# Semaphore bundles of the attention and FFN layers rewritten as classes, and bf16 mask tables built and loaded as 16-bit words

A Trainium2 kernel in raw Bass, reviewed for correctness before it was run.

## The reference

~~~python
import jax, jax.numpy as jnp
from jax import lax
import numpy as np
D_MODEL = 1024
BATCH = 1
SEQ = 1024
DEPTH = 2
N_HEADS = 16
HEAD_DIM = 64
ROPE_THETA = 10000.0
RMS_EPS = 1e-6
NEG_INF = -1e30
BIG = 1e30
NSA_KV_GROUPS = 2
CMP_BLOCK = 32
CMP_STRIDE = 16
CMP_HIDDEN = 256
SEL_BLOCK = 64
SEL_TOP_N = 16
WINDOW = 512
NSA_Q_BLOCK = 32
DSA_KV_RANK = 256
IDX_HEADS = 8
IDX_DIM = 64
DSA_TOP_K_MAX = 256
DSA_Q_BLOCK = 128
D_FF = 2816
CONV_WIDTH = 3
NSA_Q_W = N_HEADS * HEAD_DIM
NSA_KV_W = NSA_KV_GROUPS * HEAD_DIM
NSA_IN_W = NSA_Q_W + 6 * NSA_KV_W + 3 * N_HEADS
DSA_IN_W = N_HEADS * HEAD_DIM + DSA_KV_RANK + IDX_HEADS * IDX_DIM + IDX_DIM + IDX_HEADS
N_NSA = (DEPTH + 1) // 2
N_DSA = DEPTH // 2
kernel_name = "hybrid_nsa_dsa_convffn_trunk"
def rms_norm(x, g):
    xf = x.astype(jnp.float32)
    y = xf * lax.rsqrt(jnp.mean(xf * xf, axis=-1, keepdims=True) + RMS_EPS)
    return (y * g.astype(jnp.float32)).astype(x.dtype)
def rope(x, pos):
    half = x.shape[-1] // 2
    inv = ROPE_THETA ** (-jnp.arange(half, dtype=jnp.float32) / half)
    ang = pos.astype(jnp.float32)[:, None] * inv[None, :]
    cos, sin = jnp.cos(ang), jnp.sin(ang)
    if x.ndim == 4:
        cos, sin = cos[:, None, :], sin[:, None, :]
    xf = x.astype(jnp.float32)
    x1, x2 = xf[..., :half], xf[..., half:]
    return jnp.concatenate([x1 * cos - x2 * sin, x2 * cos + x1 * sin], axis=-1).astype(x.dtype)
def masked_softmax(s, mask):
    s = jnp.where(mask, s.astype(jnp.float32), NEG_INF)
    return jnp.where(mask, jax.nn.softmax(s, axis=-1), 0.0)
def sweep_query_blocks(fn, seq, q_block):
    starts = jnp.arange(seq // q_block, dtype=jnp.int32) * q_block
    out = lax.map(fn, starts)
    nb, b, q, f = out.shape
    return out.transpose(1, 0, 2, 3).reshape(b, nb * q, f)
def nsa_mixer(h, w_in, pe_k, w1_k, w2_k, pe_v, w1_v, w2_v, w_out):
    B, S, _ = h.shape
    G, HPG, dh = NSA_KV_GROUPS, N_HEADS // NSA_KV_GROUPS, HEAD_DIM
    pos = jnp.arange(S, dtype=jnp.int32)
    proj = h @ w_in
    q, kc, vc, ks, vs, kw, vw, gate = jnp.split(
        proj, np.cumsum([NSA_Q_W] + [NSA_KV_W] * 6).tolist(), axis=-1)
    q = rope(q.reshape(B, S, N_HEADS, dh), pos).reshape(B, S, G, HPG, dh) * dh ** -0.5
    kvshape = (B, S, G, dh)
    ks = rope(ks.reshape(kvshape), pos)
    kw = rope(kw.reshape(kvshape), pos)
    vs = vs.reshape(kvshape)
    vw = vw.reshape(kvshape)
    gate = jax.nn.sigmoid(gate.astype(jnp.float32)).reshape(B, S, G, HPG, 3).astype(h.dtype)
    n_cmp = (S - CMP_BLOCK) // CMP_STRIDE + 1
    cmp_idx = np.arange(n_cmp)[:, None] * CMP_STRIDE + np.arange(CMP_BLOCK)[None, :]
    cmp_end = jnp.asarray(cmp_idx[:, -1], dtype=jnp.int32)
    def compress(xt, pe, w1, w2):
        blocks = xt[:, cmp_idx] + pe[None, None, :, None, :]
        blocks = blocks.transpose(0, 1, 3, 2, 4).reshape(B, n_cmp, G, CMP_BLOCK * dh)
        return jax.nn.gelu(blocks @ w1) @ w2
    k_cmp = rope(compress(kc.reshape(kvshape), pe_k, w1_k, w2_k), cmp_end)
    v_cmp = compress(vc.reshape(kvshape), pe_v, w1_v, w2_v)
    n_sel = S // SEL_BLOCK
    top_n = min(SEL_TOP_N, n_sel)
    ci = np.arange(n_cmp)[:, None]
    sj = np.arange(n_sel)[None, :]
    agg = jnp.asarray((ci * CMP_STRIDE <= sj * SEL_BLOCK + SEL_BLOCK - 1)
                      & (ci * CMP_STRIDE + CMP_BLOCK - 1 >= sj * SEL_BLOCK), dtype=jnp.float32)
    ks_blocks = ks.reshape(B, n_sel, SEL_BLOCK, G, dh).transpose(0, 3, 1, 2, 4)
    vs_blocks = vs.reshape(B, n_sel, SEL_BLOCK, G, dh).transpose(0, 3, 1, 2, 4)
    gather_blocks = jax.vmap(jax.vmap(lambda kb, ib: kb[ib]))
    blk = jnp.arange(n_sel, dtype=jnp.int32)
    kw_pad = jnp.pad(kw, ((0, 0), (WINDOW, 0), (0, 0), (0, 0)))
    vw_pad = jnp.pad(vw, ((0, 0), (WINDOW, 0), (0, 0), (0, 0)))
    Q = NSA_Q_BLOCK
    def block(s0):
        t = s0 + jnp.arange(Q, dtype=jnp.int32)
        qb = lax.dynamic_slice_in_dim(q, s0, Q, axis=1)
        gb = lax.dynamic_slice_in_dim(gate, s0, Q, axis=1)
        s_c = jnp.einsum('bqghd,bngd->bghqn', qb, k_cmp)
        p_c = masked_softmax(s_c, cmp_end[None, :] <= t[:, None])
        o_c = jnp.einsum('bghqn,bngd->bqghd', p_c.astype(v_cmp.dtype), v_cmp)
        imp = jnp.einsum('bghqn,nj->bgqj', p_c, agg)
        cur = t // SEL_BLOCK
        forced = (blk[None, :] == 0) | (blk[None, :] == cur[:, None]) | (blk[None, :] == cur[:, None] - 1)
        causal_blk = blk[None, :] * SEL_BLOCK <= t[:, None]
        imp = jnp.where(causal_blk, jnp.where(forced, BIG, imp), NEG_INF)
        _, sel = lax.top_k(imp, top_n)
        k_s = gather_blocks(ks_blocks, sel).reshape(B, G, Q, top_n * SEL_BLOCK, dh)
        v_s = gather_blocks(vs_blocks, sel).reshape(B, G, Q, top_n * SEL_BLOCK, dh)
        tok = (sel[..., None] * SEL_BLOCK + jnp.arange(SEL_BLOCK, dtype=jnp.int32)).reshape(
            B, G, Q, top_n * SEL_BLOCK)
        m_s = (tok <= t[None, None, :, None])[:, :, None]
        s_s = jnp.einsum('bqghd,bgqkd->bghqk', qb, k_s)
        p_s = masked_softmax(s_s, m_s)
        o_s = jnp.einsum('bghqk,bgqkd->bqghd', p_s.astype(v_s.dtype), v_s)
        k_w = lax.dynamic_slice_in_dim(kw_pad, s0, Q + WINDOW, axis=1)
        v_w = lax.dynamic_slice_in_dim(vw_pad, s0, Q + WINDOW, axis=1)
        kpos = s0 - WINDOW + jnp.arange(Q + WINDOW, dtype=jnp.int32)
        dist = t[:, None] - kpos[None, :]
        m_w = (dist >= 0) & (dist < WINDOW) & (kpos[None, :] >= 0)
        s_w = jnp.einsum('bqghd,bkgd->bghqk', qb, k_w)
        p_w = masked_softmax(s_w, m_w)
        o_w = jnp.einsum('bghqk,bkgd->bqghd', p_w.astype(v_w.dtype), v_w)
        o = gb[..., 0:1] * o_c + gb[..., 1:2] * o_s + gb[..., 2:3] * o_w
        return o.reshape(B, Q, N_HEADS * dh)
    return sweep_query_blocks(block, S, Q) @ w_out
def dsa_mixer(h, w_in, kv_norm, w_uk, w_uv, w_out):
    B, S, _ = h.shape
    dh = HEAD_DIM
    pos = jnp.arange(S, dtype=jnp.int32)
    proj = h @ w_in
    q, c, qi, ki, wi = jnp.split(
        proj, np.cumsum([N_HEADS * dh, DSA_KV_RANK, IDX_HEADS * IDX_DIM, IDX_DIM]).tolist(), axis=-1)
    q = rope(q.reshape(B, S, N_HEADS, dh), pos) * dh ** -0.5
    c = rms_norm(c, kv_norm)
    k = rope(c @ w_uk, pos)
    v = c @ w_uv
    qi = rope(qi.reshape(B, S, IDX_HEADS, IDX_DIM), pos) * IDX_DIM ** -0.5
    ki = rope(ki, pos)
    wi = wi * IDX_HEADS ** -0.5
    top_k = min(DSA_TOP_K_MAX, S // 4)
    gather_keys = jax.vmap(lambda xb, ib: xb[ib])
    Q = DSA_Q_BLOCK
    def block(s0):
        t = s0 + jnp.arange(Q, dtype=jnp.int32)
        qb = lax.dynamic_slice_in_dim(q, s0, Q, axis=1)
        qib = lax.dynamic_slice_in_dim(qi, s0, Q, axis=1)
        wib = lax.dynamic_slice_in_dim(wi, s0, Q, axis=1)
        rel = jax.nn.relu(jnp.einsum('bqhd,bsd->bqhs', qib, ki).astype(jnp.float32))
        score = jnp.einsum('bqh,bqhs->bqs', wib.astype(jnp.float32), rel)
        score = jnp.where(pos[None, :] <= t[:, None], score, NEG_INF)
        _, sel = lax.top_k(score, top_k)
        k_s = gather_keys(k, sel)
        v_s = gather_keys(v, sel)
        s = jnp.einsum('bqhd,bqkd->bhqk', qb, k_s)
        p = masked_softmax(s, (sel <= t[None, :, None])[:, None])
        o = jnp.einsum('bhqk,bqkd->bqhd', p.astype(v_s.dtype), v_s)
        return o.reshape(B, Q, N_HEADS * dh)
    return sweep_query_blocks(block, S, Q) @ w_out
def conv_ffn(h, w_up, conv_w, conv_b, w_down):
    u = h @ w_up
    u = lax.conv_general_dilated(
        u, conv_w[:, None, :], window_strides=(1,), padding=((CONV_WIDTH - 1, 0),),
        dimension_numbers=('NWC', 'WIO', 'NWC'), feature_group_count=u.shape[-1]) + conv_b
    val, gate = jnp.split(u, 2, axis=-1)
    return (jax.nn.gelu(gate) * val) @ w_down
def setup_inputs(seed: int = 0) -> dict:
    key = jax.random.key(seed)
    ks = jax.random.split(key, 20)
    dh = HEAD_DIM
    def nrm(k, shape, scale):
        return jax.random.normal(k, shape, dtype=jnp.float32) * scale
    return {
        "x": nrm(ks[0], (BATCH, SEQ, D_MODEL), 1.0),
        "norm_g": 1.0 + nrm(ks[1], (DEPTH, 4, D_MODEL), 0.02),
        "nsa_w_in": nrm(ks[2], (N_NSA, D_MODEL, NSA_IN_W), D_MODEL ** -0.5),
        "nsa_cmp_pe_k": nrm(ks[3], (N_NSA, CMP_BLOCK, dh), 0.1),
        "nsa_cmp_w1_k": nrm(ks[4], (N_NSA, CMP_BLOCK * dh, CMP_HIDDEN), (CMP_BLOCK * dh) ** -0.5),
        "nsa_cmp_w2_k": nrm(ks[5], (N_NSA, CMP_HIDDEN, dh), CMP_HIDDEN ** -0.5),
        "nsa_cmp_pe_v": nrm(ks[6], (N_NSA, CMP_BLOCK, dh), 0.1),
        "nsa_cmp_w1_v": nrm(ks[7], (N_NSA, CMP_BLOCK * dh, CMP_HIDDEN), (CMP_BLOCK * dh) ** -0.5),
        "nsa_cmp_w2_v": nrm(ks[8], (N_NSA, CMP_HIDDEN, dh), CMP_HIDDEN ** -0.5),
        "nsa_w_out": nrm(ks[9], (N_NSA, N_HEADS * dh, D_MODEL), (N_HEADS * dh) ** -0.5),
        "dsa_w_in": nrm(ks[10], (N_DSA, D_MODEL, DSA_IN_W), D_MODEL ** -0.5),
        "dsa_kv_norm": 1.0 + nrm(ks[11], (N_DSA, DSA_KV_RANK), 0.02),
        "dsa_w_uk": nrm(ks[12], (N_DSA, DSA_KV_RANK, dh), DSA_KV_RANK ** -0.5),
        "dsa_w_uv": nrm(ks[13], (N_DSA, DSA_KV_RANK, dh), DSA_KV_RANK ** -0.5),
        "dsa_w_out": nrm(ks[14], (N_DSA, N_HEADS * dh, D_MODEL), (N_HEADS * dh) ** -0.5),
        "ffn_w_up": nrm(ks[15], (DEPTH, D_MODEL, 2 * D_FF), D_MODEL ** -0.5),
        "ffn_conv_w": nrm(ks[16], (DEPTH, CONV_WIDTH, 2 * D_FF), CONV_WIDTH ** -0.5),
        "ffn_conv_b": nrm(ks[17], (DEPTH, 2 * D_FF), 0.02),
        "ffn_w_down": nrm(ks[18], (DEPTH, D_FF, D_MODEL), D_FF ** -0.5),
    }
def reference(x, norm_g, nsa_w_in, nsa_cmp_pe_k, nsa_cmp_w1_k, nsa_cmp_w2_k,
              nsa_cmp_pe_v, nsa_cmp_w1_v, nsa_cmp_w2_v, nsa_w_out,
              dsa_w_in, dsa_kv_norm, dsa_w_uk, dsa_w_uv, dsa_w_out,
              ffn_w_up, ffn_conv_w, ffn_conv_b, ffn_w_down):
    for i in range(DEPTH):
        h = rms_norm(x, norm_g[i, 0])
        if i % 2 == 0:
            j = i // 2
            y = nsa_mixer(h, nsa_w_in[j], nsa_cmp_pe_k[j], nsa_cmp_w1_k[j], nsa_cmp_w2_k[j],
                          nsa_cmp_pe_v[j], nsa_cmp_w1_v[j], nsa_cmp_w2_v[j], nsa_w_out[j])
        else:
            j = i // 2
            y = dsa_mixer(h, dsa_w_in[j], dsa_kv_norm[j], dsa_w_uk[j], dsa_w_uv[j], dsa_w_out[j])
        x = x + rms_norm(y, norm_g[i, 1])
        y = conv_ffn(rms_norm(x, norm_g[i, 2]), ffn_w_up[i], ffn_conv_w[i], ffn_conv_b[i], ffn_w_down[i])
        x = x + rms_norm(y, norm_g[i, 3])
    return x
_drawn_inputs = setup_inputs
def setup_inputs(seed=0):
    import zlib
    import numpy as np
    out = dict(_drawn_inputs(seed))
    spreads = {}
    factors = {'nsa_cmp_pe_k': 2.682, 'dsa_kv_norm': 4.97}
    for name, (base, spread) in spreads.items():
        noise = np.random.default_rng([zlib.crc32(name.encode()), seed]).standard_normal(out[name].shape)
        drawn = base * np.exp(spread * noise) if base else spread * noise
        out[name] = __import__('jax').numpy.asarray(drawn.astype(out[name].dtype))
    for name, factor in factors.items():
        out[name] = (out[name] * factor).astype(out[name].dtype)
    return out
~~~

## The kernel before

This version passed the check below.

Parts that the change does not touch are left out, as marked.

~~~python
import concourse.bass as bass
from concourse import mybir
from contextlib import ExitStack
F32 = mybir.dt.float32
F32R = mybir.dt.float32r
BF16 = mybir.dt.bfloat16
I32 = mybir.dt.int32
ALU = mybir.AluOpType
ACT = mybir.ActivationFunctionType
AX = mybir.AxisListType
P = 128
T = 1024
D = 1024
DT = D // P
HALF = 512
QT = T // P
NH = 16
DH = 64
PAIRS = NH // 2
DFF = 2816
CT_FF = DFF // P
EPS = 1e-6
NCMP = 63
TOPK = 256
MASKED = -1e30
# ... lines 26 to 95 left out
def trunk(nc, A, out, stop=99):
    ctx = ExitStack()
    with ctx:
        def semaphore(name):
            return ctx.enter_context(nc.semaphore(name))
        def sb(name, shape, dt, scope=None):
            return (scope or ctx).enter_context(nc.sbuf_tensor(name, shape, dt))
        HH = sb("HH", [P, DT, T], F32R)
        HL = sb("HL", [P, DT, T], F32R)
        WR = sb("WR", [P, 2, T], F32)
        WH = sb("WH", [P, 3, T], F32R)
        WL = sb("WL", [P, 3, T], F32R)
        COLS = sb("COLS", [P, 98], F32)
        IDENT = sb("IDENT", [P, P], F32)
        ONES = sb("ONES", [P, P], F32)
        EPSC = sb("EPSC", [P, 1], F32)
        TOUCH = sb("TOUCH", [P, 1], F32)
        TAPS = [sb(f"TAPS{n}", [P, 4, 2 * CT_FF], F32) for n in range(2)]
# ... lines 114 to 116 left out
        XT = [sb("XT_a", [P, DT, T], F32, scope)]
        XN = sb("XN", [P, QT, D], F32, scope)
        SQ = [sb("SQ_a", [P, 2, DT, HALF], F32, scope)]
        ACC = [sb("ACC_a", [P, 2, HALF], F32, scope)]
        RT = [sb("RT_a", [P, 2, HALF], F32, scope)]
        ROWS = sb("ROWS", [P, 4, P], F32, scope)
        CONV = sb("CONV", [P, 3, P], F32, scope)
        scope.close()
        N = {}
# ... lines 126 to 167 left out
        Y = []
        FF = []
        for tag in ("b", "c"):
# ... lines 171 to 179 left out
            FF.append(dict(
                U=sb("U_" + tag, [P, 2 + T], F32, inner),
                CV=sb("CV_" + tag, [P, 2, HALF], F32, inner),
                CG=sb("CG_" + tag, [P, 2, HALF], F32, inner),
                HIDH=sb("HIDH_" + tag, [P, 4, T], F32R, inner),
                HIDL=sb("HIDL_" + tag, [P, 4, T], F32R, inner)))
            inner.close()
            inner = ExitStack()
            XO = sb("XO_" + tag, [P, 2, D], F32, inner)
            inner.close()
            scope.close()
        M = {}
# ... lines 192 to 223 left out
        PS = ctx.enter_context(nc.psum_tensor("PS", [P, 8, HALF], F32))
        def bank(b):
            return PS[:, b, :]
        x_save = nc.dram_tensor("x_save", [P, DT, T], F32).ap()
        oh_save = nc.dram_tensor("oh_save", [PAIRS, P, T], F32).ap()
        ol_save = nc.dram_tensor("ol_save", [PAIRS, P, T], F32).ap()
        plan = WeightPlan()
        out_mm = semaphore("out_mm")
        out_ev = semaphore("out_ev")
        k0_mm = semaphore("k0_mm")
        c_mm = semaphore("c_mm")
        k1_mm = semaphore("k1_mm")
        i_mm = semaphore("i_mm")
        proj = [semaphore("a0_proj"), semaphore("a1_proj")]
        up_mm = [semaphore("f0_up"), semaphore("f1_up")]
        down_add = [semaphore("f0_da"), semaphore("f1_da")]
# ... lines 240 to 262 left out
        F = [ffn_plan(0)]
# ... lines 264 to 269 left out
        w_raw = [semaphore("w_raw0"), semaphore("w_raw1")]
        w_hi = semaphore("w_hi")
        w_split = semaphore("w_split")
# ... lines 273 to 309 left out
        KVN = 64
        PEK = 66
        consts = semaphore("consts")
        rows = semaphore("rows")
        x_in = [semaphore(f"x_in{t}") for t in range(QT)]
        x_tr = semaphore("x_tr")
        x_ev = [semaphore("x_ev_d"), semaphore("x_ev_a")]
        cols_tr = semaphore("cols_tr")
        cols_ev = semaphore("cols_ev")
        ready = semaphore("ready")
        n_sq = semaphore("n_sq")
        n_acc = semaphore("n_acc")
        n_sum = semaphore("n_sum")
        n_root = semaphore("n_root")
        n_rec = semaphore("n_rec")
        n_y = semaphore("n_y")
        n_x = semaphore("n_x")
        n_h = semaphore("n_h")
        n_hh = semaphore("n_hh")
        n_hl = semaphore("n_hl")
        saved = semaphore("saved")
        restored = semaphore("restored")
# ... lines 332 to 343 left out
        PASS_END = {}
        for (site, kind, hf), (k, j, g) in passes.items():
            PASS_END[k] = (n_x, 8 * (j + 1)) if kind == "post" else (n_hl, 8 * (j + 1))
        POOLED = {}
# ... lines 348 to 417 left out
        def norm_pe(pe, site):
            b = site_buf[site]
            for kind in ("post", "pre"):
                for hf in range(2):
                    if (site, kind, hf) not in passes:
                        continue
                    k, j, g = passes[site, kind, hf]
                    pe.wait_ge(n_acc, k + 1)
                    if k >= 2:
                        pe.wait_ge(n_root, k - 1)
                    nc.tensor.matmul(bank(6 + hf), ONES[:, :], ACC[b][:, hf, :], start=True,
                                     stop=True).then_inc(n_sum, 1)
        units0, steps0, uchunks0, owner0, C0 = attention_plan(("full", "near"))
        units1, steps1, uchunks1, owner1, C1 = attention_plan(("full",))
        class Layer:
            pass
        def layer(tag, B, units, steps, uchunks, owner, C, nb, infos, full, group):
            a = Layer()
            a.B, a.units, a.steps, a.uchunks, a.owner, a.C, a.nb = B, units, steps, uchunks, owner, C, nb
            a.NU = len(units)
            a.infos, a.full, a.group = infos, full, group
            a.proj = proj[0 if tag == "a0" else 1]
            for name in ("rot", "t1", "t2", "qf", "qhi", "qlo", "qk", "mx", "ex", "tp", "ph",
                         "pl", "pv", "ob", "cb", "sp", "consts"):
                setattr(a, name, semaphore(tag + "_" + name))
            return a
        A0 = layer("a0", N, units0, steps0, uchunks0, owner0, C0, 2, L0, ("KSH", "KSL", "VSH", "VSL"),
                   lambda m: m // 4)
        A1 = layer("a1", M, units1, steps1, uchunks1, owner1, C1, 1, L1, ("KDH", "KDL", "VH", "VL"),
                   lambda m: 0)
        def rotate_act(dst, src, scale=1.0):
            for q in range(4):
                o = 32 * (q ^ 1)
                last = nc.scalar.activation(dst[32 * q:32 * q + 32, :], src[o:o + 32, :], ACT.Copy,
                                            scale=scale)
            return last
        def view(t, g, *rest):
            return t[(slice(None), bass.ds(g, 1)) + rest].rearrange("p a k -> p (a k)")
        def scores_pe(pe, a, m, u):
            i, h, kind = a.units[u]
            B = a.B
            if u == 0:
                pe.wait_ge(a.qlo, 2 * m + 1)
            if u == a.NU // 2:
                pe.wait_ge(a.qlo, 2 * m + 2)
            if u >= 2:
                pe.wait_ge(a.ex, m * a.NU + u - 1)
            b0 = 2 * (u % 2)
            q = B["QS"][:, h, i * P:(i + 1) * P]
            g = a.group(m)
            if kind == "full":
                KH, KL = B[a.full[0]], B[a.full[1]]
# ... lines 470 to 486 left out
            else:
# ... lines 488 to 508 left out
                last = nc.tensor.matmul(dst, B["IDB"][:, :], B["CMPM"][:, i, :], start=False, stop=True)
            last.then_inc(a.qk, 1)
        def p_slot(a, u):
            return u % 2 if a.nb == 1 else 0
        def transposes_pe(pe, a, m, s):
            for item in a.steps[s]:
                chunk = item[2]
                if chunk >= 2:
                    pe.wait_ge(a.pl, m * a.C + chunk - 1)
                b = 4 + chunk % 2
                if item[0] == "out":
                    i = item[1]
                    pe.wait_ge(a.ob, m * 2 * QT + 2 * i + 2)
                    last = nc.tensor.transpose(PS[:, b, 0:P], a.B["ON"][:, i % 2, :], IDENT[:, :])
                else:
                    u = item[1]
                    pe.wait_ge(a.ex, m * a.NU + u + 1)
                    kind = a.units[u][2]
                    src = a.B["PX" if kind == "full" else "PY"]
                    for n, blk in enumerate(item[4]):
                        last = nc.tensor.transpose(PS[:, b, n * P:(n + 1) * P],
                                                   src[:, p_slot(a, u), blk * P:(blk + 1) * P],
                                                   IDENT[:, :])
                last.then_inc(a.tp, 1)
        def output_pe(pe, a, m, u):
            i, h, kind = a.units[u]
            B = a.B
            t = 2 * i + h
            if u % a.nb == 0 and t > 0:
                pe.wait_ge(a.ob, m * 2 * QT + t)
            g = a.group(m)
            groups = []
# ... lines 541 to 548 left out
            for col, blocks in groups:
                dst = PS[:, 6, col * DH:(col + 1) * DH]
                for n, (x, VH, VL, tile) in enumerate(blocks):
                    item = a.uchunks[u][x // 4]
                    if item[2] != waited:
                        waited = item[2]
                        pe.wait_ge(a.pl, m * a.C + item[2] + 1)
                    ph = B["PTH"][:, item[3] % 4, x % 4, :]
                    pl = B["PTL"][:, item[3] % 4, x % 4, :]
# ... lines 558 to 614 left out
        def rope_dve_3(dve, a, k, hf):
            dve.wait_ge(a.qhi, k + 1)
            tok = slice(hf * HALF, (hf + 1) * HALF)
            QS, QF = a.B["QS"], a.B["QF"]
# ... lines 619 to 628 left out
        def pair_act(act, a, m, following):
            B = a.B
# ... lines 631 to 677 left out
        def maxima_dve(dve, a, m, u):
# ... lines 679 to 682 left out
            NMX = a.B["NMX"]
# ... lines 684 to 692 left out
        def combine_dve(dve, a, m, t):
            i, h, d, e = t // 2, t % 2, t % 2, t % 4
            B = a.B
# ... lines 696 to 698 left out
            if a.nb == 2:
                nc.vector.reciprocal(B["RD"][:, d, :], B["DEN"][:, e, :]).then_inc(a.cb, 1)
                dve.wait_ge(a.cb, base + 1)
                nc.vector.tensor_tensor(B["GS"][:, d, :], B["RD"][:, d, :],
                                        B["GATE"][:, i, bass.ds(6 * m + 3 * h, 3)],
                                        ALU.mult).then_inc(a.cb, 1)
                dve.wait_ge(a.cb, base + 2)
                nc.vector.tensor_tensor(B["T3"][:, :, :],
                                        PS[:, 6, 0:3 * DH].rearrange("p (b n) -> p b n", b=3),
                                        B["GS"][:, d, :].unsqueeze(2).broadcast_to([P, 3, DH]),
                                        ALU.mult).then_inc(a.cb, 1)
                dve.wait_ge(a.cb, base + 3)
                nc.vector.tensor_reduce(on, B["T3"][:, :, :].rearrange("p b n -> p n b"), op=ALU.add,
                                        axis=AX.X).then_inc(a.ob, 1)
            else:
                nc.vector.reciprocal(B["RD"][:, d, 1:2], B["DEN"][:, e, 1:2]).then_inc(a.cb, 1)
                dve.wait_ge(a.cb, base + 1)
                nc.vector.tensor_scalar(on, PS[:, 6, DH:2 * DH], B["RD"][:, d, 1:2], None,
                                        ALU.mult).then_inc(a.ob, 1)
        def pair_dve(dve, a, m, following):
            maxima_dve(dve, a, m, 0)
            for s in range(len(a.steps)):
                if s + 1 < a.NU:
                    maxima_dve(dve, a, m, s + 1)
                for item in a.steps[s]:
                    dve.wait_ge(a.ph, m * a.C + item[2] + 1)
                    if item[0] == "out" and item[1] == 0:
                        dve.wait_ge(a.sp, 32 * m + 1)
# ... lines 727 to 729 left out
                    if item[0] != "out":
                        src = src.rearrange("p (n q) -> p n q", n=n)
                    nc.vector.tensor_tensor(lo, src, hi.bitcast(F32), ALU.subtract).then_inc(a.pl, 1)
                u = s - 2
                if 0 <= u < a.NU and (u + 1) % a.nb == 0:
# ... lines 735 to 744 left out
        def pair_pool(pool, a, m, following):
            for k, hf in ((2 * m + 1, 1), (2 * m + 2, 0)):
                if hf == 0 and not following:
                    continue
                if hf == 0:
                    split(pool, a.infos["q"][0], m)
                pool.wait_ge(a.rot, k + 1)
                tok = slice(hf * HALF, (hf + 1) * HALF)
                nc.gpsimd.tensor_tensor(a.B["ROT"][:, :], a.B["ROT"][:, :], a.B["SIN"][:, tok],
                                        ALU.mult).then_inc(a.t2, 1)
        def attention_pe(pe, a):
            qproj_half(pe, a, 0, 0, 0, 0, DT, first=True)
# ... lines 757 to 759 left out
        def attention_act(act, a):
            rope_act_1(act, a, 0)
            rope_act_2(act, a, 0, 0, 0, None)
            if a.nb == 2:
                act.wait_ge(sem0["zero"], 2)
            with act.Fori(0, PAIRS - 1) as m:
                pair_act(act, a, m, True)
# ... lines 767 to 774 left out
        def attention_pool(pool, a):
            pool.wait_ge(a.rot, 1)
            nc.gpsimd.tensor_tensor(a.B["ROT"][:, :], a.B["ROT"][:, :], a.B["SIN"][:, 0:HALF],
                                    ALU.mult).then_inc(a.t2, 1)
            with pool.Fori(0, PAIRS - 1) as m:
                pair_pool(pool, a, m, True)
            pair_pool(pool, a, PAIRS - 1, False)
        o_in = semaphore("o_in")
        def attention_sp(sp, a, wq, wout, layer_no):
            OTH, OTL = (a.B[x][:, :].bitcast(F32) for x in ("OTH", "OTL"))
            HHW, HLW = (x[:, :, :].bitcast(F32) for x in (HH, HL))
            with sp.Fori(0, PAIRS - 1) as m:
                load(sp, a.infos["q"][0], wq(m + 1), DT, m)
                sp.wait_ge(a.pl, (m + 1) * a.C)
                sp.dma_start(oh_save[bass.ds(m, 1), :, :].rearrange("a p t -> p (a t)"),
                             OTH).then_inc(a.sp, 16)
                sp.dma_start(ol_save[bass.ds(m, 1), :, :].rearrange("a p t -> p (a t)"),
                             OTL).then_inc(a.sp, 16)
            last = PAIRS - 1
            sp.wait_ge(a.proj, 2 * PAIRS)
            sp.wait_ge(a.sp, 32 * last + 1)
            sp.dma_start(HHW[:, 0:last, :], oh_save[0:last].rearrange("a p t -> p a t")).then_inc(o_in, 16)
            sp.dma_start(HLW[:, 0:last, :], ol_save[0:last].rearrange("a p t -> p a t")).then_inc(o_in, 16)
            for b in range(2):
                load(sp, a.infos["out"][b], wout(b), DT, 0)
            sp.wait_ge(a.pl, PAIRS * a.C)
            sp.dma_start(HHW[:, last, :], OTH).then_inc(o_in, 16)
            sp.dma_start(HLW[:, last, :], OTL).then_inc(o_in, 16)
# ... lines 803 to 810 left out
                for b in range(2):
                    info = a.infos["out"][b]
                    pe.wait_ge(w_split, at(info["n"], m) + 1)
                    for hf in range(2):
                        pe.wait_ge(out_ev, 16 * n + 4 * m + 2 * b + hf + 1)
                        last = project(bank(2 * b + hf), info, hf)
                        last.then_inc(out_mm, 1)
        def outproj_act(act, n):
            with act.Fori(0, 4) as m:
                for b in range(2):
                    for hf in range(2):
                        act.wait_ge(out_mm, 16 * n + 4 * m + 2 * b + hf + 1)
                        nc.scalar.activation(
                            Y[n][:, bass.ds(2 * m + b, 1), hf * HALF:(hf + 1) * HALF],
                            bank(2 * b + hf), ACT.Copy).then_inc(out_ev, 1)
        def ffn_sems(tag):
            f = Layer()
            f.up, f.da = (x[0 if tag == "f0" else 1] for x in (up_mm, down_add))
            for name in ("ue", "ce", "cv", "gl", "mu", "hh", "hl", "dn", "zero"):
                setattr(f, name, semaphore(tag + "_" + name))
            return f
        FS = [ffn_sems("f0"), ffn_sems("f1")]
        def up_pe(pe, f, infos, it, g, site=None):
            for t in range(4):
                pe.wait_ge(w_split, at(infos[t]["n"], it) + 1)
                for hf in range(2):
                    n = 8 * g + 2 * t + hf
                    pe.wait_ge(f.ue, n + 1)
                    if site is not None and t == 0:
                        pe.wait_ge(n_hl, 8 * (passes[site, "pre", hf][1] + 1))
                    last = project(bank((2 * t + hf) % 4), infos[t], hf)
                    last.then_inc(f.up, 1)
        def down_pe(pe, f, b, infos, it, g):
            HIDH, HIDL = FF[b[0]]["HIDH"], FF[b[0]]["HIDL"]
            pe.wait_ge(f.hl, 4 * g + 4)
            pe.wait_ge(w_split, at(infos[1]["n"], it) + 1)
            w = [weights(x) for x in infos]
            for m in range(DT):
                for hf in range(2):
                    tok = slice(hf * HALF, (hf + 1) * HALF)
                    n = 16 * g + 2 * m + hf
                    bk = 4 + (2 * m + hf) % 4
                    pe.wait_ge(f.da, n + 1)
                    for c in range(2):
                        last = product(bank(bk), w[c][0][:, m, :], w[c][1][:, m, :],
                                       HIDH[:, 2 * b[1] + c, tok], HIDL[:, 2 * b[1] + c, tok],
                                       c == 0, c == 1)
                    last.then_inc(f.dn, 1)
        def ffn_pe(pe, n):
            f, p = FS[n], F[n]
# ... lines 861 to 867 left out
        def up_act(act, n, g, buf):
            f, B = FS[n], FF[n]
            for c in range(2):
                for vg in range(2):
                    C = B["CV"] if vg == 0 else B["CG"]
                    w2 = tap(n, 2, 2 * g + c, vg)
                    bias = tap(n, 3, 2 * g + c, vg)
                    for hf in range(2):
                        q = 4 * c + 2 * vg + hf
                        act.wait_ge(f.up, 8 * g + q + 1)
                        if not (isinstance(g, int) and g == 0 and q < 2):
                            act.wait_ge(f.cv, 8 * g + q - 1 + (1 - hf))
                        if not (isinstance(g, int) and g == 0 and c == 0):
                            act.wait_ge(f.hl, 4 * g + 2 * c - 2 + hf + 1)
                        nc.scalar.activation(B["U"][:, 2 + hf * HALF:2 + (hf + 1) * HALF],
                                             bank(q % 4), ACT.Copy)
                        nc.scalar.activation(C[:, hf, :], bank(q % 4), ACT.Identity, bias=bias,
                                             scale=w2).then_inc(f.ue, 1)
                for hf in range(2):
                    act.wait_ge(f.cv, 8 * g + 4 * c + 2 + hf + 1)
                    nc.scalar.activation(B["CG"][:, hf, :], B["CG"][:, hf, :],
                                         ACT.Gelu_apprx_tanh).then_inc(f.gl, 1)
                for hf in range(2):
                    act.wait_ge(f.mu, 4 * g + 2 * c + hf + 1)
                    nc.scalar.activation(
                        B["HIDH"][:, 2 * buf + c, hf * HALF:(hf + 1) * HALF], B["CV"][:, hf, :],
                        ACT.Copy).then_inc(f.hh, 1)
        def tap(n, which, ch, vg):
            if isinstance(ch, int):
# ... lines 897 to 899 left out
        def up_dve(dve, n, g, buf):
            f, B = FS[n], FF[n]
            for c in range(2):
                for vg in range(2):
                    C = B["CV"] if vg == 0 else B["CG"]
                    for hf in range(2):
                        q = 4 * c + 2 * vg + hf
                        dve.wait_ge(f.ue, 4 + 8 * g + q + 1)
                        o = hf * HALF
                        nc.vector.scalar_tensor_tensor(
                            out=C[:, hf, :], in0=B["U"][:, 1 + o:1 + o + HALF],
                            scalar=tap(n, 1, 2 * g + c, vg), in1=C[:, hf, :], op0=ALU.mult,
                            op1=ALU.add).then_inc(f.ce, 1)
                        dve.wait_ge(f.ce, 8 * g + q + 1)
                        nc.vector.scalar_tensor_tensor(
                            out=C[:, hf, :], in0=B["U"][:, o:o + HALF],
                            scalar=tap(n, 0, 2 * g + c, vg), in1=C[:, hf, :], op0=ALU.mult,
                            op1=ALU.add).then_inc(f.cv, 1)
                for hf in range(2):
                    dve.wait_ge(f.gl, 4 * g + 2 * c + hf + 1)
                    nc.vector.tensor_tensor(B["CV"][:, hf, :], B["CV"][:, hf, :], B["CG"][:, hf, :],
                                            ALU.mult).then_inc(f.mu, 1)
                for hf in range(2):
                    dve.wait_ge(f.hh, 4 * g + 2 * c + hf + 1)
                    tok = slice(hf * HALF, (hf + 1) * HALF)
                    nc.vector.tensor_tensor(B["HIDL"][:, 2 * buf + c, tok], B["CV"][:, hf, :],
                                            B["HIDH"][:, 2 * buf + c, tok].bitcast(F32),
                                            ALU.subtract).then_inc(f.hl, 1)
        def down_dve(dve, n, g):
            f = FS[n]
            for m in range(DT):
                for hf in range(2):
                    tok = slice(hf * HALF, (hf + 1) * HALF)
                    dve.wait_ge(f.dn, 16 * g + 2 * m + hf + 1)
                    nc.vector.tensor_tensor(Y[n][:, m, tok], bank(4 + (2 * m + hf) % 4),
                                            Y[n][:, m, tok], ALU.add).then_inc(f.da, 1)
        def ffn_act(act, n):
            f = FS[n]
            act.wait_ge(f.zero, 1)
            up_act(act, n, 0, 0)
            with act.Fori(0, 5) as it:
                act.wait_ge(f.da, 32 * it + 4)
                up_act(act, n, 2 * it + 1, 1)
                act.wait_ge(f.da, 32 * it + 16 + 4)
                up_act(act, n, 2 * it + 2, 0)
        def ffn_dve(dve, n):
            f, B = FS[n], FF[n]
            nc.vector.memset(B["U"][:, 0:2], 0.0)
            nc.vector.memset(Y[n][:, :, :], 0.0).then_inc(f.zero, 1)
            dve.wait_ge(f.zero, 1)
            up_dve(dve, n, 0, 0)
            with dve.Fori(0, 5) as it:
# ... lines 952 to 956 left out
        def ffn_sp(sp, n):
            p = F[n]
            wu = A["ffn_w_up"][n].rearrange("(k p) n -> p k n", p=P)
            wd = A["ffn_w_down"][n].rearrange("(c p) n -> c p n", p=P)
            def up(infos, g, it):
                for c in range(2):
                    for vg in range(2):
# ... lines 964 to 995 left out
        sem0 = {name: semaphore("k0_" + name) for name in (
            "consts", "zero", "ev", "rope", "rh", "rl", "vtr", "vdone", "gex", "xf", "xh", "xl",
            "gelu", "gh", "gl", "c2", "c2ev", "w2", "w2h", "w2l", "chain")}
        KEY_TILES = {2: ("KSH", "KSL"), 4: ("KWH", "KWL")}
        VAL_TILES = {3: 0, 5: 1, 6: 2}
        def kv_columns(j):
            return 1024 + P * j if j < 6 else 1840 - P
        def prep0_loads(sp):
            for j in range(2):
                load(sp, L0["kv"][j], columns("nsa_w_in", kv_columns(j)), DT)
        def prep0_sp(sp):
            for j in range(2, 7):
                load(sp, L0["kv"][j], columns("nsa_w_in", kv_columns(j)), DT)
            sp.wait_ge(saved, 16)
            sp.wait_ge(n_hl, 16)
            for name, src in (("COS", "c_cos"), ("SIN", "c_sin"), ("IDB", "c_identb"), ("TRI", "c_tri"),
                              ("WINM", "c_win"), ("CMPM", "c_cmp"), ("VALID", "c_valid")):
                dst = N[name]
                sp.dma_start(dst[(slice(None),) * len(dst.shape)], A[src]).then_inc(sem0["consts"], 16)
            for kv, name in enumerate(("nsa_cmp_w2_k", "nsa_cmp_w2_v")):
                sp.dma_start(N["W2F"][:, kv, :, :],
                             A[name][0].rearrange("(a p) d -> p a d", p=P)).then_inc(sem0["w2"], 16)
            for kv, name in enumerate(("nsa_cmp_w1_k", "nsa_cmp_w1_v")):
                src = A[name][0].rearrange("(s p) n -> p s n", p=P)
                for j in range(4):
                    load(sp, L0["w1"][4 * kv + j], src[:, 4 * j:4 * j + 4, :], 4)
            load(sp, L0["q0"], nsa_q(0), DT)
        def prep0_pool(pool):
            for x in L0["kv"] + L0["w1"] + [L0["q0"]]:
                split(pool, x)
        def prep0_pe(pe):
            def value_transposes(v):
                j = {0: 3, 1: 5, 2: 6}[v // 2]
                pe.wait_ge(sem0["ev"], 2 * j + v % 2 + 1)
                if v >= 2:
                    pe.wait_ge(sem0["vdone"], v - 1)
                for blk in range(4):
                    last = nc.tensor.transpose(PS[:, 4 + v % 2, blk * P:(blk + 1) * P],
                                               N["VT"][:, v % 2, blk * P:(blk + 1) * P], IDENT[:, :])
                last.then_inc(sem0["vtr"], 1)
            for u in range(14):
                j, hf = u // 2, u % 2
                pe.wait_ge(w_split, L0["kv"][j]["n"] + 1)
                pe.wait_ge(n_hl, 8 * (hf + 1))
                if u >= 4:
                    pe.wait_ge(sem0["ev"], u - 3)
                project(bank(u % 4), L0["kv"][j], hf).then_inc(k0_mm, 1)
                if u >= 1 and (u - 1) // 2 in VAL_TILES:
                    value_transposes(2 * VAL_TILES[(u - 1) // 2] + (u - 1) % 2)
            value_transposes(5)
            for q in range(8):
                kv, j = q // 4, q % 4
                info = L0["w1"][q]
                pe.wait_ge(w_split, info["n"] + 1)
                pe.wait_ge(sem0["xl"], q + 1)
                if q == 0:
                    pe.wait_ge(sem0["ev"], 14)
                for st in range(4):
                    for ht in range(2):
# ... lines 1055 to 1059 left out
                last.then_inc(c_mm, 1)
            pe.wait_ge(sem0["vdone"], 6)
            for kv in range(2):
                pe.wait_ge(sem0["w2l"], 1)
                pe.wait_ge(sem0["gl"], kv + 1)
                GH, GL = N["GH"], N["GL"]
                for ht in range(2):
# ... lines 1067 to 1071 left out
                    else:
                        last = product(PS[:, 5, 0:DH], GH[:, ht, :], GL[:, ht, :],
                                       N["W2H"][:, 1, ht, 0, :], N["W2L"][:, 1, ht, 0, :],
                                       ht == 0, ht == 1)
                last.then_inc(sem0["c2"], 1)
        def prep0_act(act):
            S = sem0
            act.wait_ge(saved, 16)
            act.wait_ge(n_hl, 16)
            act.wait_ge(S["zero"], 1)
            keys = 0
            for u in range(15):
                if u < 14:
# ... lines 1085 to 1097 left out
                    elif j in KEY_TILES:
# ... lines 1099 to 1103 left out
                        KH = N[KEY_TILES[j][0]]
# ... lines 1105 to 1115 left out
                if u >= 1 and (u - 1) // 2 in VAL_TILES:
# ... lines 1117 to 1120 left out
                    if j < 6:
                        VH = N["VSH"] if j == 3 else N["VWH"]
# ... lines 1123 to 1159 left out
        def prep0_dve(dve):
            S = sem0
# ... lines 1162 to 1164 left out
            nc.vector.memset(N["VCH"][:, :, :].bitcast(F32), 0.0)
            nc.vector.memset(N["VCL"][:, :, :].bitcast(F32), 0.0).then_inc(S["zero"], 1)
            dve.wait_ge(S["zero"], 1)
            steps = [0]
            def link(instruction):
# ... lines 1170 to 1173 left out
            for u in range(15):
                if u < 14 and u // 2 in KEY_TILES:
                    j, hf = u // 2, u % 2
                    tok = slice(hf * HALF, (hf + 1) * HALF)
                    dve.wait_ge(S["consts"], 16 * 7)
                    dve.wait_ge(S["ev"], u + 1)
                    QF, ROT = N["QF"], N["ROT"]
# ... lines 1181 to 1185 left out
                    KH, KL = (N[x] for x in KEY_TILES[j])
# ... lines 1187 to 1194 left out
                if u >= 1 and (u - 1) // 2 in VAL_TILES:
# ... lines 1196 to 1200 left out
                    if j < 6:
                        VH, VL = (N["VSH"], N["VSL"]) if j == 3 else (N["VWH"], N["VWL"])
# ... lines 1203 to 1232 left out
            for kv in range(2):
                dve.wait_ge(S["gh"], kv + 1)
                nc.vector.tensor_tensor(N["GL"][:, :, :], N["GF"][:, :, :], N["GH"][:, :, :].bitcast(F32),
                                        ALU.subtract).then_inc(S["gl"], 1)
            dve.wait_ge(S["c2ev"], 1)
            QF, ROT = (N[x][:, 0:P].rearrange("p (g n) -> p g n", g=2) for x in ("QF", "ROT"))
# ... lines 1239 to 1252 left out
            dve.wait_ge(S["rl"], 6)
            nc.vector.memset(N["PY"][:, 0, :], 0.0).then_inc(S["zero"], 1)
        prep0 = dict(sp_loads=prep0_loads, sp=prep0_sp, pool=prep0_pool, pe=prep0_pe, act=prep0_act,
                     dve=prep0_dve)
        sem1 = {name: semaphore("k1_" + name) for name in (
            "consts", "wkv", "ev", "rope", "rh", "rl", "vtr", "vdone", "sq", "sum", "root", "cn",
            "wh", "wl", "ch", "cl", "kv", "chain", "zero", "rot", "t1", "qhi", "qlo", "sc", "rel",
            "acc")}
        def prep1_loads(sp):
            for j, col in enumerate((1024, 1152, 1728, 1736)):
                if j < 2:
                    load(sp, L1["c"][j], columns("dsa_w_in", col), DT)
        def prep1_sp(sp):
            for j, col in enumerate((1024, 1152, 1728, 1736)):
                if j >= 2:
                    load(sp, L1["c"][j], columns("dsa_w_in", col), DT)
            sp.wait_ge(saved, 32)
            sp.wait_ge(n_hl, 48)
            for name, src in (("COS", "c_cos"), ("SIN", "c_sin"), ("IDB", "c_identb"), ("TRI", "c_tri")):
                sp.dma_start(M[name][:, :], A[src]).then_inc(sem1["consts"], 16)
            for n, name in enumerate(("dsa_w_uk", "dsa_w_uv")):
                sp.dma_start(M["WKVF"][:, :, DH * n:DH * n + DH],
                             A[name][0].rearrange("(a p) d -> p a d", p=P)).then_inc(sem1["wkv"], 16)
            load(sp, L1["i0"], columns("dsa_w_in", 1280), DT)
            with sp.Fori(0, 3) as j:
                load(sp, L1["i"][0], columns("dsa_w_in", 1408 + P * j), DT, j)
            load(sp, L1["q0"], dsa_q(0), DT)
        def prep1_pool(pool):
            for x in L1["c"] + [L1["i0"]]:
                split(pool, x)
            with pool.Fori(0, 3) as j:
                split(pool, L1["i"][0], j)
            split(pool, L1["q0"])
        def prep1_pe(pe):
            S = sem1
# ... lines 1288 to 1323 left out
            with pe.Fori(0, 4) as j:
                pe.wait_ge(w_split, L1["i0"]["n"] + j + 1)
                for hf in range(2):
                    project(bank(6 + hf), L1["i0"], hf).then_inc(i_mm, 1)
                pe.wait_ge(S["qlo"], 2 * j + 2)
                for n in range(12):
                    i, h = 2 + n // 2, n % 2
# ... lines 1331 to 1342 left out
        def prep1_act(act):
            S = sem1
            QF, ROT = M["QF"], M["ROT"]
# ... lines 1346 to 1422 left out
        def prep1_dve(dve):
            S = sem1
            QF, ROT = M["QF"], M["ROT"]
# ... lines 1426 to 1482 left out
            Z = M["Z"]
# ... lines 1484 to 1522 left out
            CNT, POS, SG, KK = M["CNT"], M["POS"], M["SG"], M["KK"]
# ... lines 1524 to 1574 left out
        xo_tr = semaphore("xo_tr")
        xo_ev = [semaphore("xo_ev_d"), semaphore("xo_ev_a")]
        stored = [semaphore("stored0"), semaphore("stored1")]
# ... lines 1578 to 1679 left out
        def _(dve):
# ... lines 1681 to 1692 left out
            for n in range(4):
                dve.wait_ge(cols_tr, n + 1)
                w = (98, P, P, 96)[n]
                dst = COLS[:, :] if n == 0 else CONV[:, n - 1, 0:w]
                nc.vector.tensor_copy(dst, PS[:, 4 + n % 2, 0:w]).then_inc(cols_ev, 1)
            dve.wait_ge(cols_ev, 4)
            flat = CONV[:, :, :].rearrange("p a n -> p (a n)")
# ... lines 1700 to 1725 left out
        def _(pe):
            pe.wait_ge(consts, 16)
            for t in range(QT):
                pe.wait_ge(x_in[t], 16)
# ... lines 1730 to 1765 left out
            for t in range(QT):
                for hd in range(2):
                    n = 2 * t + hd
                    if n >= 4:
                        pe.wait_ge(xo_ev[n % 2], n // 2 - 1)
                    for d in range(4):
                        last = nc.tensor.transpose(PS[:, n % 4, d * P:(d + 1) * P],
                                                   XT[final][:, 4 * hd + d, t * P:(t + 1) * P],
                                                   IDENT[:, :])
                    last.then_inc(xo_tr, 1)
_INS = ["x", "norm_g", "nsa_w_in", "nsa_cmp_pe_k", "nsa_cmp_w1_k", "nsa_cmp_w2_k", "nsa_cmp_pe_v",
        "nsa_cmp_w1_v", "nsa_cmp_w2_v", "nsa_w_out", "dsa_w_in", "dsa_kv_norm", "dsa_w_uk", "dsa_w_uv",
        "dsa_w_out", "ffn_w_up", "ffn_conv_w", "ffn_conv_b", "ffn_w_down"]
def tables():
    import numpy as np
    import ml_dtypes
    bf16 = ml_dtypes.bfloat16
    p = np.arange(P)
    inv = np.float32(10000.0) ** (-np.arange(32, dtype=np.float32) / np.float32(32))
    ang = np.arange(1040, dtype=np.float32)[None, :] * inv.astype(np.float32)[p % 32][:, None]
    sign = np.where(p % DH < 32, -1.0, 1.0).astype(np.float32)[:, None]
    q, k = p[:, None], p[None, :]
    tok = np.arange(T).reshape(QT, P)
    end = 31 + 16 * np.arange(DH)
    allowed = (end[None, None, :] <= tok[:, :, None]) & (np.arange(DH) < NCMP)[None, None, :]
    masked = np.float32(MASKED)
    return {
        "c_ident": np.eye(P, dtype=np.float32),
        "c_identb": np.eye(P, dtype=np.float32).astype(bf16),
        "c_cos": np.cos(ang).astype(np.float32),
        "c_sin": (np.sin(ang) * sign).astype(np.float32),
        "c_tri": np.where(k <= q, np.float32(0), masked).astype(bf16),
        "c_win": np.where(k > q, np.float32(0), masked).astype(bf16),
        "c_cmp": np.ascontiguousarray(
            np.where(allowed, np.float32(0), masked).transpose(1, 0, 2)).astype(bf16),
        "c_valid": (p >= 31).astype(np.float32)[:, None],
    }
def kernel(**inputs):
    import numpy as np
    import concourse.bacc as bacc
    from concourse.bass_utils import run_bass_kernel_spmd
    nc = bacc.Bacc("TRN2", target_bir_lowering=False, num_devices=1)
    arrays, A = {}, {}
    given = {name: np.ascontiguousarray(inputs[name]) for name in _INS}
    for name, a in {**given, **tables()}.items():
        arrays[f"in_{name}"] = a
        A[name] = nc.dram_tensor(f"in_{name}", a.shape, mybir.dt.from_np(a.dtype),
                                 kind="ExternalInput").ap()
    out = nc.dram_tensor("out_0", (1, T, D), F32, kind="ExternalOutput").ap()
    trunk(nc, A, out)
    return run_bass_kernel_spmd(nc, [arrays], core_ids=[0]).results[0]["out_0"]
~~~

## The change

The attention and FFN semaphore bundles become small classes whose constructors name each semaphore explicitly, replacing a `setattr` loop over names. The bf16 constants (identity, causal, window and compressed masks) are now made on the host with plain NumPy by keeping the top 16 bits of each float32, which removes the `ml_dtypes` dependency. They travel as uint16 DRAM tensors and land through a uint16 view of the same bf16 SBUF tiles, so the matmuls that use them stay as they were.

~~~diff
--- before.py
+++ after.py
@@ -4,8 +4,9 @@
 F32 = mybir.dt.float32
 F32R = mybir.dt.float32r
 BF16 = mybir.dt.bfloat16
 I32 = mybir.dt.int32
+U16 = mybir.dt.uint16
 ALU = mybir.AluOpType
 ACT = mybir.ActivationFunctionType
 AX = mybir.AxisListType
 P = 128
@@ -429,18 +430,29 @@
                                      stop=True).then_inc(n_sum, 1)
         units0, steps0, uchunks0, owner0, C0 = attention_plan(("full", "near"))
         units1, steps1, uchunks1, owner1, C1 = attention_plan(("full",))
         class Layer:
-            pass
+            def __init__(self, tag):
+                self.proj = proj[0 if tag == "a0" else 1]
+                self.rot, self.t1, self.t2, self.qf = (
+                    semaphore(tag + x) for x in ("_rot", "_t1", "_t2", "_qf"))
+                self.qhi = semaphore(tag + "_qhi")
+                self.qlo = semaphore(tag + "_qlo")
+                self.qk = semaphore(tag + "_qk")
+                self.mx = semaphore(tag + "_mx")
+                self.ex = semaphore(tag + "_ex")
+                self.tp = semaphore(tag + "_tp")
+                self.ph = semaphore(tag + "_ph")
+                self.pl = semaphore(tag + "_pl")
+                self.pv = semaphore(tag + "_pv")
+                self.cb = semaphore(tag + "_cb")
+                self.ob = semaphore(tag + "_ob")
+                self.sp = semaphore(tag + "_sp")
         def layer(tag, B, units, steps, uchunks, owner, C, nb, infos, full, group):
-            a = Layer()
+            a = Layer(tag)
             a.B, a.units, a.steps, a.uchunks, a.owner, a.C, a.nb = B, units, steps, uchunks, owner, C, nb
             a.NU = len(units)
             a.infos, a.full, a.group = infos, full, group
-            a.proj = proj[0 if tag == "a0" else 1]
-            for name in ("rot", "t1", "t2", "qf", "qhi", "qlo", "qk", "mx", "ex", "tp", "ph",
-                         "pl", "pv", "ob", "cb", "sp", "consts"):
-                setattr(a, name, semaphore(tag + "_" + name))
             return a
         A0 = layer("a0", N, units0, steps0, uchunks0, owner0, C0, 2, L0, ("KSH", "KSL", "VSH", "VSL"),
                    lambda m: m // 4)
         A1 = layer("a1", M, units1, steps1, uchunks1, owner1, C1, 1, L1, ("KDH", "KDL", "VH", "VL"),
@@ -822,15 +834,22 @@
                         act.wait_ge(out_mm, 16 * n + 4 * m + 2 * b + hf + 1)
                         nc.scalar.activation(
                             Y[n][:, bass.ds(2 * m + b, 1), hf * HALF:(hf + 1) * HALF],
                             bank(2 * b + hf), ACT.Copy).then_inc(out_ev, 1)
-        def ffn_sems(tag):
-            f = Layer()
-            f.up, f.da = (x[0 if tag == "f0" else 1] for x in (up_mm, down_add))
-            for name in ("ue", "ce", "cv", "gl", "mu", "hh", "hl", "dn", "zero"):
-                setattr(f, name, semaphore(tag + "_" + name))
-            return f
-        FS = [ffn_sems("f0"), ffn_sems("f1")]
+        class Ffn:
+            def __init__(self, tag):
+                n = 0 if tag == "f0" else 1
+                self.up, self.da = up_mm[n], down_add[n]
+                self.zero = semaphore(tag + "_zero")
+                self.ue = semaphore(tag + "_ue")
+                self.ce = semaphore(tag + "_ce")
+                self.cv = semaphore(tag + "_cv")
+                self.gl = semaphore(tag + "_gl")
+                self.mu = semaphore(tag + "_mu")
+                self.hh = semaphore(tag + "_hh")
+                self.hl = semaphore(tag + "_hl")
+                self.dn = semaphore(tag + "_dn")
+        FS = [Ffn("f0"), Ffn("f1")]
         def up_pe(pe, f, infos, it, g, site=None):
             for t in range(4):
                 pe.wait_ge(w_split, at(infos[t]["n"], it) + 1)
                 for hf in range(2):
@@ -1009,10 +1028,12 @@
             sp.wait_ge(saved, 16)
             sp.wait_ge(n_hl, 16)
             for name, src in (("COS", "c_cos"), ("SIN", "c_sin"), ("IDB", "c_identb"), ("TRI", "c_tri"),
                               ("WINM", "c_win"), ("CMPM", "c_cmp"), ("VALID", "c_valid")):
-                dst = N[name]
-                sp.dma_start(dst[(slice(None),) * len(dst.shape)], A[src]).then_inc(sem0["consts"], 16)
+                dst = N[name][(slice(None),) * len(N[name].shape)]
+                if name in ("IDB", "TRI", "WINM", "CMPM"):
+                    dst = dst.bitcast(U16)
+                sp.dma_start(dst, A[src]).then_inc(sem0["consts"], 16)
             for kv, name in enumerate(("nsa_cmp_w2_k", "nsa_cmp_w2_v")):
                 sp.dma_start(N["W2F"][:, kv, :, :],
                              A[name][0].rearrange("(a p) d -> p a d", p=P)).then_inc(sem0["w2"], 16)
             for kv, name in enumerate(("nsa_cmp_w1_k", "nsa_cmp_w1_v")):
@@ -1268,9 +1289,12 @@
                     load(sp, L1["c"][j], columns("dsa_w_in", col), DT)
             sp.wait_ge(saved, 32)
             sp.wait_ge(n_hl, 48)
             for name, src in (("COS", "c_cos"), ("SIN", "c_sin"), ("IDB", "c_identb"), ("TRI", "c_tri")):
-                sp.dma_start(M[name][:, :], A[src]).then_inc(sem1["consts"], 16)
+                dst = M[name][:, :]
+                if name in ("IDB", "TRI"):
+                    dst = dst.bitcast(U16)
+                sp.dma_start(dst, A[src]).then_inc(sem1["consts"], 16)
             for n, name in enumerate(("dsa_w_uk", "dsa_w_uv")):
                 sp.dma_start(M["WKVF"][:, :, DH * n:DH * n + DH],
                              A[name][0].rearrange("(a p) d -> p a d", p=P)).then_inc(sem1["wkv"], 16)
             load(sp, L1["i0"], columns("dsa_w_in", 1280), DT)
@@ -1777,10 +1801,10 @@
         "nsa_cmp_w1_v", "nsa_cmp_w2_v", "nsa_w_out", "dsa_w_in", "dsa_kv_norm", "dsa_w_uk", "dsa_w_uv",
         "dsa_w_out", "ffn_w_up", "ffn_conv_w", "ffn_conv_b", "ffn_w_down"]
 def tables():
     import numpy as np
-    import ml_dtypes
-    bf16 = ml_dtypes.bfloat16
+    def bf16(a):
+        return (np.ascontiguousarray(a, np.float32).view(np.uint32) >> 16).astype(np.uint16)
     p = np.arange(P)
     inv = np.float32(10000.0) ** (-np.arange(32, dtype=np.float32) / np.float32(32))
     ang = np.arange(1040, dtype=np.float32)[None, :] * inv.astype(np.float32)[p % 32][:, None]
     sign = np.where(p % DH < 32, -1.0, 1.0).astype(np.float32)[:, None]
@@ -1790,15 +1814,14 @@
     allowed = (end[None, None, :] <= tok[:, :, None]) & (np.arange(DH) < NCMP)[None, None, :]
     masked = np.float32(MASKED)
     return {
         "c_ident": np.eye(P, dtype=np.float32),
-        "c_identb": np.eye(P, dtype=np.float32).astype(bf16),
+        "c_identb": bf16(np.eye(P)),
         "c_cos": np.cos(ang).astype(np.float32),
         "c_sin": (np.sin(ang) * sign).astype(np.float32),
-        "c_tri": np.where(k <= q, np.float32(0), masked).astype(bf16),
-        "c_win": np.where(k > q, np.float32(0), masked).astype(bf16),
-        "c_cmp": np.ascontiguousarray(
-            np.where(allowed, np.float32(0), masked).transpose(1, 0, 2)).astype(bf16),
+        "c_tri": bf16(np.where(k <= q, np.float32(0), masked)),
+        "c_win": bf16(np.where(k > q, np.float32(0), masked)),
+        "c_cmp": bf16(np.where(allowed, np.float32(0), masked).transpose(1, 0, 2)),
         "c_valid": (p >= 31).astype(np.float32)[:, None],
     }
 def kernel(**inputs):
     import numpy as np
~~~

## The check

The check is the build for the chip, then a run in the instruction-level simulator with its race detector on. The run must end, and the outputs must be finite and agree with the reference within bounds. The ways it can end:

A. it passes
B. a data race: two accesses to the same memory (SBUF, PSUM or DRAM) that nothing orders, a PSUM bank conflict among them
C. a semaphore race: a wait that different increments can meet, or an increment or clear that is not ordered with a wait and can change what the wait sees
D. deadlock or hang: instructions wait on each other for ever, whether the build finds the cycle, the simulator stops, or the run times out
E. NaN or inf turns up in an output or on the way
F. wrong values: finite, but they differ from the reference by more than the check allows
G. a read of memory that was never written or still holds another tile's data, or an access out of bounds
H. the build refuses the kernel: no space, an operand or instruction that the hardware rules do not allow, or a check of the builder such as low-precision accumulation
I. the chip stops the program with an error

## The review, before the run

**Semaphore bundles.** The old list for a layer was rot, t1, t2, qf, qhi, qlo, qk, mx, ex, tp, ph, pl, pv, ob, cb, sp, consts.
- The new `Layer.__init__` creates all of these except `consts`, plus `proj`.
- No visible code reads or increments `a.consts`. The constant loads count on `sem0["consts"]` and `sem1["consts"]`, and the DVE wait is `dve.wait_ge(S["consts"], 16 * 7)`. A hidden wait on `a.consts` would have no visible producer, and the old version ran to the end, so the attribute looks dead.
- `Ffn` has up, da, zero, ue, ce, cv, gl, mu, hh, hl and dn, which is every name the old loop and the tuple gave.
- `up_mm[n]`, `down_add[n]` and `proj[...]` pick the same index by tag as before.

Names keep the form tag plus suffix, so there is no duplicate. Each constructor runs once per tag, so no two layers share a semaphore. The generator in `self.rot, self.t1, self.t2, self.qf = (...)` yields four values in the matching order. Creation order changes and two semaphores disappear; nothing visible depends on index order. No wait or increment is edited, so all counts per trip stand.

**Constant loads.** The first loop still issues seven DMAs of 16 on `sem0["consts"]`, 112 in all, which equals the wait. The second still issues four. The same waits on `saved` and `n_hl` precede them, so reuse of the underlying SBUF is ordered as before.

**DMA dtypes.** The DRAM tensor takes `mybir.dt.from_np(a.dtype)`, now uint16, and the destination is `dst.bitcast(U16)`. Both sides are uint16, so the sync queue is not asked to cast. The Trainium skill's page "DMA: Bandwidth & Descriptors" says a casting DMA must be issued from GpSimd, so a missed name would matter.
- First loop: IDB, TRI, WINM and CMPM are viewed as U16, matching `c_identb`, `c_tri`, `c_win` and `c_cmp`. COS, SIN and VALID stay fp32.
- Second loop: IDB and TRI only, with COS and SIN fp32.

The tables and the views therefore match one for one. Element width is 2 bytes before and after, so shape, byte range and alignment do not move. The kernel already uses same-width bitcasts as DMA destinations, for example `HHW`.

**Host packing.** `np.ascontiguousarray(a, np.float32).view(np.uint32) >> 16` converts the float64 `np.eye(P)` first, keeps the shape, and makes the transposed `c_cmp` contiguous. The shift is unsigned. 1.0 becomes 0x3F80 and 0 becomes 0, both exact.

**Mask value.** -1e30 is 0xF149F2CA. Rounding gave 0xF14A, about -1.0003e30. Truncation gives 0xF149, about -9.953e29. It is finite and still swamps any score, so exp of a masked score minus a live maximum is 0. A fully masked compressed row still has every entry equal to its maximum, as before. The top-k runs on query tiles 2 to 7, where each row has at least 257 causal keys for 256 places, so a masked key cannot be chosen by rank.

**Least trusted place.** The new magnitude is below `MASKED`, while the old one was above it. A hidden strict comparison against exactly `MASKED` in the indexer would flip. The visible code has none, and ranking or softmax does not care. The dropped `consts` attribute comes second.

**Unchanged.** PSUM banks, matmul start and stop flags, slot reuse and loops are untouched.

Chances: A 94%, B 0.5%, C 0.5%, D 0.5%, E 0.5%, F 1.5%, G 0.5%, H 1.5%, I 0.5%.

Forecast: A

## The result

The version passed the check.

## Which parts matter

Each of these was run through the same check:

- the change without its part at lines 439 to 832 (from `a.proj = proj[0 if tag == "a0" else 1]`) of the kernel before: was refused by the build ("AssertionError: semaphore name "a0_rot" already allocated /   line 1835, in kernel: trunk(nc, A, out) /   line 460, in trunk: A0 = layer("a0", N, units0, steps0, uchunks0, owner0, C0, 2, L0, ("KSH", "KSL", "VSH", "VSL"),")
- the change without its part at lines 1013 to 1014 (from `dst = N[name]`) of the kernel before: was refused by the build ("ValueError: only gpsimd can initiate dmas that cast (dtypes that differ, or float32r to float32r), but attempted to cast in_=AP(tensor=DRamTensorHandle(name='in_c_identb', shape=VecI64([128, 128]), dtype=dt.uint16, base_partition=0, manual_sbuf_range=None, manual_base_name=None, donated_from=None), offset=0, ap=[[128, 128], [1, 128]], const_val=None, runtime_checks=(), dep_tracking_offset=None) to out=AP(tensor=SBTensorHandle(name='n_IDB', shape=VecI64([128, 128]), dtype=dt.bfloat16, base_partition=0, manual_sbuf_range=None, manual_base_name=None, donate")

## Why

The change passed. It has three risky places: the semaphore bundles, the dtype of the constant loads and the rounding of the mask.

**Bundles.** `Layer.__init__` creates every name of the old loop except `consts`, and `Ffn` creates every name of the old `ffn_sems`. No wait or increment was edited, so every count per trip is that of the version that passed before. What makes this sound is that the old loop was removed in the same change.

The run without the part at lines 439 to 832 shows this. With the old loop, and by the line range the old `ffn_sems` too, kept beside the new constructor, the build stopped at the first name made twice: `semaphore name "a0_rot" already allocated`, raised from the line that makes `A0`. The slip is loud, because the builder refuses a second semaphore of the same name.

Dropping `consts` is settled by the pass. A use of `a.consts` in any engine body would look up an attribute that no longer exists, and the whole kernel is built before it runs. The visible constant loads count on `sem0["consts"]` and `sem1["consts"]`.

**Constant loads.** `tables()` now returns uint16 arrays for the four tables that were bf16, and `mybir.dt.from_np(a.dtype)` gives their DRAM tensors that dtype. The SBUF tiles stay bf16, so the DMA must see them through `dst.bitcast(U16)`. The list `("IDB", "TRI", "WINM", "CMPM")` matches the four tables that went through `bf16(...)`, and `("IDB", "TRI")` matches the two that the second loop loads again.

The run without the part at lines 1013 to 1014 shows the slip: `only gpsimd can initiate dmas that cast`, with `in_c_identb` as uint16 and `n_IDB` as bfloat16. COS and SIN come before IDB in that loop and are fp32 on both sides, so IDB is the first transfer that can fail.

A missing name in the second loop, or the old tables under the new views, should meet the same refusal. Both are not run. Putting COS, SIN or VALID in the list would view an fp32 tile as uint16 against an fp32 source; that is not run either.

**Ordering.** The first loop still issues seven DMAs of 16, so `dve.wait_ge(S["consts"], 16 * 7)` asks for all 112 and no partial total can meet it. The waits on `saved` and `n_hl` before each loop are unchanged, so the SBUF that the tables land in is free as before.

**Values.** The matmuls still read the tiles as bf16, for instance `nc.tensor.matmul(dst, B["IDB"][:, :], B["CMPM"][:, i, :], start=False, stop=True)`. Keeping the top half of 1.0 and 0 is exact. For -1e30, which is 0xF149F2CA, rounding gave 0xF14A and truncation gives 0xF149, about -9.953e29. Beside any ordinary score both act as minus infinity. The conversion to float32 inside `bf16` matters: `np.eye(P)` is float64, and without it the uint32 view would show halves of doubles (not run).

**Not settled.** No run isolates truncation from rounding, the contiguous copy of `c_cmp`, or the second load loop. The pass shows only that together they stay within bounds. Truncation could cost accuracy in a table whose low bits carry information, and no such table goes through `bf16(...)` here.

## On a chip

Nothing shown ran on a chip. By the code, the change moves the same number of 2-byte elements to the same addresses, with a slightly smaller mask value among them, and leaves every semaphore count alone, so it adds little new risk there, but timing and anything else the simulator does not model stay open for the kernel as a whole. The Trainium skill's page "DMA: Bandwidth & Descriptors" says that only the full increment means the data has landed, and the wait for 112 on the seven transfers keeps to that.

## The review in hindsight

The forecast was right. Two steps decided it: listing the semaphore names against the old loops, and matching tables to views, ended by "The tables and the views therefore match one for one." The remark that "a missed name would matter" is what the run without the first bitcast confirmed, down to the rule about casting.

The review put the least trust in the magnitude of the mask. No run isolates that, so the ranking is neither confirmed nor refuted; the runs with a part left out test only the pairing of views with tables and the removal of the old semaphore loop. One reason in the review is weak. Its sentence "so there is no duplicate" gives the naming pattern as the reason. The firmer reason is that the diff deletes the `setattr` loop; with the loop kept, the same pattern is exactly what collides.

## What to carry to other kernels

When a constant's host dtype changes, match every DMA that loads it: source and destination dtypes must agree on a queue other than GpSimd's, and the build refuses the first pair that differs. When semaphores move into a constructor, check that the old creation is gone as well as that every name still in use is present, because a name allocated twice is refused. When rounding is replaced by truncation, work out each constant that is really stored; 0 and 1.0 are exact in bf16, and a large finite mask value has to stay far below the scores, with a check for code that compares against its exact value.
